# A change to a kernel

A Trainium2 kernel in raw Bass. Each change is traced through the code before it is run; then its result is given, and at the end why.

## The inputs

From the reference program:

~~~python
D_MODEL = 1024
BATCH = 1
SEQ = 512
DEPTH = 2
CHUNK = 64
Q_BLOCK = 128
EPS = 1e-6
NEG_INF = -1e30
MLA_HEADS = 8
QK_NOPE = 64
QK_ROPE = 32
V_HEAD = 64
Q_LORA = 256
KV_LORA = 128
ROPE_THETA = 10000.0
MLA_WIDTH = MLA_HEADS * V_HEAD
POOL_WINDOWS = (2, 4, 8, 16)
POOL_GROUPS = 4
POOL_GROUP_DIM = 64
POOL_WIDTH = POOL_GROUPS * POOL_GROUP_DIM
POOL_MAX_WIN = 16
SGU_BLOCK = 128
SGU_GROUPS = 4
SGU_GROUP_DIM = 64
SGU_WIDTH = SGU_GROUPS * SGU_GROUP_DIM
CONV_K = 3
CONV_WIDTH = 256
N_BRANCH = 4
D_FF = ((8 * D_MODEL + 3 * 256 - 1) // (3 * 256)) * 256
IN_SIZES = (Q_LORA, KV_LORA, QK_ROPE, POOL_WIDTH, SGU_WIDTH, SGU_WIDTH,
            CONV_WIDTH, CONV_WIDTH, CONV_WIDTH, N_BRANCH * D_MODEL)
IN_WIDTH = sum(IN_SIZES)
N_A = DEPTH // 2
N_B = DEPTH - N_A
LEFT_CHUNKS = 8
BAND = (LEFT_CHUNKS + 1) * CHUNK
PAD = LEFT_CHUNKS * CHUNK
D_RNN = D_MODEL
LRU_BLOCKS = 8
LRU_BW = D_RNN // LRU_BLOCKS
CONV_W = 4
LRU_C = 8.0
N_HEADS = 16
HEAD_DIM = D_MODEL // N_HEADS
def setup_inputs(seed=0):
    out = dict(first_inputs(seed))
    for name, value in second_inputs(seed + 1).items():
        if name != "x":
            out[name + "_2"] = value
    return out
def setup_inputs(seed=0):
    import zlib
    import numpy as np
    out = dict(_drawn_inputs(seed))
    spreads = {}
    factors = {'g_cq': 6.738,
     'g_ckv': 4.102,
     'a_norm_2': 4.298,
     'a_conv_b_2': 3.94,
     'a_b_gate_2': 8.0,
     'kv_norm_2': 8.0,
     'k_norm_2': 8.0,
     'b_norm_2': 8.0,
     'b_q_norm_2': 8.0,
     'b_rel_bias_2': 8.0}
    for name, (base, spread) in spreads.items():
        noise = np.random.default_rng([zlib.crc32(name.encode()), seed]).standard_normal(out[name].shape)
        drawn = base * np.exp(spread * noise) if base else spread * noise
        out[name] = __import__('jax').numpy.asarray(drawn.astype(out[name].dtype))
    for name, factor in factors.items():
        out[name] = (out[name] * factor).astype(out[name].dtype)
    return out
~~~

## The kernel

This version passes the check below. Parts that the changes do not touch are left out, as marked.

~~~python
import concourse.bass as bass
from concourse import mybir
from contextlib import ExitStack
F32 = mybir.dt.float32
F32R = mybir.dt.float32r
ALU = mybir.AluOpType
ACT = mybir.ActivationFunctionType
AX = mybir.AxisListType
P = 128
S = 512
D = 1024
DT = D // P
# ... lines 13 to 21 left out
FFN_WINDOWS, FFN_PLAIN = 16, 2
FFN_PAIRS = FFN_WINDOWS - FFN_PLAIN
COPY_G, COPY_R1, COPY_V, COPY_R2 = range(4)
BANK_Q, BANK_G, BANK_V, BANK_R = 4, 5, 6, 7
WSLOTS = 4
# ... lines 27 to 81 left out
def build(nc, xT, w_all, vecs, cossin, win_fix, pool_w, sgu_wT, sgu_b, sgu_g, bias2, outT):
# ... lines 83 to 179 left out
    with ctx:
        ps = ctx.enter_context(nc.psum_tensor("ps", [P, 8, S], F32))
# ... lines 182 to 184 left out
        w_hi_ready, w_lo_ready, w_used, unit_out = sem("w_hi_ready"), sem("w_lo_ready"), sem("w_used"), sem("unit_out")
# ... lines 186 to 287 left out
        def window_unit(l, w, j=0):
            return first_units(l)["ffn"] + 8 + 3 * w + j
        def ffn_pair(l, w):
            return FFN_PAIRS * l + w - FFN_PLAIN
# ... lines 292 to 337 left out
        def _(eng):
# ... lines 339 to 362 left out
            def lows(a, b):
                first, last = -(-a // WSLOTS), b // WSLOTS
                for u in range(a, first * WSLOTS):
                    low(u, u % WSLOTS)
                with eng.Fori(first, last) as i:
                    for s in range(WSLOTS):
                        low(i * WSLOTS + s, s)
                for u in range(last * WSLOTS, b):
# ... lines 371 to 384 left out
            def low_gated(l, w):
                u, q = window_unit(l, w), ffn_pair(l, w)
# ... lines 387 to 433 left out
            for name, u0 in DOUBLE:
                lows(at, u0 + 4)
                pooled(name)
                at = u0 + 4
                if name.startswith("pre_ffn"):
                    l = int(name[-1])
                    lows(at, window_unit(l, FFN_PLAIN))
                    for w in range(FFN_PLAIN, FFN_WINDOWS):
                        low_gated(l, w)
                    at = window_unit(l, FFN_WINDOWS)
# ... lines 444 to 466 left out
        def _(act):
# ... lines 468 to 511 left out
            def tick_and_split(u0, tile):
                for k in range(DT):
                    tick(u0 + k)
# ... lines 515 to 598 left out
            for l in range(L1):
# ... lines 600 to 643 left out
                for k in range(2):
                    act.wait_ge(src_ready, SRC[f"sgu{l}"] + k + 1)
                    nc.scalar.activation(Y_hi[:, 6 + k, :], XS[:, k, :], ACT.Copy).then_inc(hi_ready, 1)
                for u in range(w0 + 14, w0 + U_IN):
                    tick(u)
                for h in range(H1):
                    slot(l, h)
                gate(l, H1 - 1, 0)
                for m, u in enumerate((U["ya"], U["ya"] + 1, U["ya"] + 2, None, U["ya"] + 3, None, None, None)):
                    if u is not None:
                        tick(u)
                    merge_hi(l, m)
                tick(U["out"])
                def post_square(name, u0, k):
                    norm_tile(name, lambda k: Dn[:, k, :], (unit_out, u0), k, None, None)
                def post_root(name, u0, src, ready):
                    nc.scalar.activation(hn[:, 0, 0:1], ones[:, 0:1], ACT.Sqrt)
                    if name.startswith("post_mix"):
                        tick(u0)
                    norm_tile(name, src, ready, DT - 1, None, None)
                    norm_root(name, D, by_token=True)
                    if name.startswith("post_ffn"):
                        tick(u0)
                    tick(u0 + 1)
                for k in range(1, U_OUT):
                    tick(U["out"] + k)
                    post_square(f"post_mix{l}", U["out"], k - 1)
                post_root(f"post_mix{l}", U["ffn"], lambda k: ps[:, (U["out"] + k) % 4, :], (w_used, U["out"]))
                norm(f"pre_ffn{l}", lambda k: X[:, k, :], (x_done, XDONE[f"post_mix{l}"]), D, True, H_dst)
                tick(U["ffn"] + 2)
                tick(U["ffn"] + 3)
                def swish(t, j):
                    e = t + l * FT
                    act.wait_ge(f_lin, e + 1)
                    nc.scalar.activation(fb[:, j % 2, :], fa[:, j % 2, :], ACT.Silu).then_inc(f_act, 1)
                def product_hi(t, j, y):
                    act.wait_ge(src_ready, SRC[f"ffn{l}"] + t + 1)
                    nc.scalar.activation(Y_hi[:, y, :], XS[:, j % 2, :], ACT.Copy).then_inc(hi_ready, 1)
                def tokens_split(k):
                    nc.scalar.activation(T_raw[:, 0:3:2, k, :], X[:, k, :].rearrange("p (h c) -> p h c", c=HS), ACT.Copy,
                                         scale=v(f"pre_ffn{l}", k)).then_inc(t_raw, 1)
                def hi_tokens(t):
                    act.wait_ge(t_sum, l + 1)
                    nc.scalar.activation(T_hi[:, t, :, :], T_raw[:, t, :, :], ACT.Copy).then_inc(t_hi, 1)
                def hi(u):
                    split_weights(u, u)
                def hi_second(w):
                    u = window_unit(l, w)
                    act.wait_ge(*loads(u, u))
                    nc.scalar.activation(w_hi[:, u % WSLOTS, S:UNIT], w_raw[:, u % WSLOTS, S:UNIT], ACT.Copy).then_inc(w_hi_ready, 1)
                def hi_sum(w, o, n):
                    act.wait_ge(g_sum, 4 * ffn_pair(l, w) + n)
                    nc.scalar.activation(G_hi[o][w % 2][:], G_raw[o][w % 2][:], ACT.Copy).then_inc(g_hi, 1)
                def copied(w, which):
                    u, q = window_unit(l, w), ffn_pair(l, w)
                    if which == COPY_G:
                        act.wait_ge(unit_out, u)
                        act.wait_ge(w_used, u + 1)
                    elif which == COPY_R1:
                        act.wait_ge(w_used, u + 2)
                    else:
                        act.wait_ge(g_mm, q * 4 + (1 if which == COPY_V else 2))
                    b = {COPY_G: BANK_G, COPY_V: BANK_V}.get(which, BANK_R)
                    nc.scalar.activation(g_copy_of(which), ps[:, b, 0:HS], ACT.Copy).then_inc(g_copy, 1)
                def gated(w):
                    t, y = 4 + w, 4 * ((1 + w // 4) % 2) + w % 4
                    act.wait_ge(f_lin, t + l * FT + 1)
                    nc.scalar.activation(fb[:, 1, :], fb[:, 0, :], ACT.Silu).then_inc(f_act, 1)
                def window(w):
                    last = w == FFN_WINDOWS - 1
                    copied(w, COPY_G)
                    if w > FFN_PLAIN:
                        product_hi(3 + w, 0, 4 * ((1 + (w - 1) // 4) % 2) + (w - 1) % 4)
                    copied(w, COPY_R1)
                    if last:
                        hi(window_unit(l, w, 3))
                    else:
                        hi_second(w + 1)
                    copied(w, COPY_V)
                    hi(window_unit(l, w, 4))
                    if not last:
                        hi_sum(w + 1, S1_, 1)
                        hi_sum(w + 1, S3_, 2)
                        hi(window_unit(l, w, 5))
                    copied(w, COPY_R2)
                    if not last:
                        hi_sum(w + 1, S2_, 3)
                        hi_sum(w + 1, S4_, 4)
                    gated(w)
                U0 = U["ffn"]
                for j in range(4):
                    swish(j, j)
                    if j < 3:
                        tick(U0 + 4 + j)
                    product_hi(j, j, j)
                    if j == 2:
                        tick(U0 + 7)
                    tokens_split(j)
                    if j == 3:
                        tick(U0 + 8)
                        tick(U0 + 9)
                swish(4, 4)
                tick(U0 + 10)
                product_hi(4, 4, 4)
                tick(U0 + 11)
                for t in (3, 0, 1, 2):
                    hi_tokens(t)
                hi_second(FFN_PLAIN)
                swish(5, 5)
                product_hi(5, 5, 5)
                hi(window_unit(l, FFN_PLAIN, 1))
                hi_sum(FFN_PLAIN, S1_, 1)
                hi_sum(FFN_PLAIN, S3_, 2)
                hi_sum(FFN_PLAIN, S2_, 3)
                hi_sum(FFN_PLAIN, S4_, 4)
                hi(window_unit(l, FFN_PLAIN, 2))
                for w in range(FFN_PLAIN, FFN_WINDOWS):
                    window(w)
                product_hi(19, 0, 3)
                if l == 0:
                    act.wait_ge(lru_vec, 1)
                    nc.scalar.activation(sp[:, 8:16], sp[:, 0:8], ACT.Exp).then_inc(lru_act, 1)
                    act.wait_ge(lru_act, 1)
                    nc.scalar.activation(sp[:, 16:24], sp[:, 8:16], ACT.Ln, bias=1.0).then_inc(lru_act, 1)
                for j in (4, 5):
                    tick(U0 + 48 + 2 * j)
                    tick(U0 + 49 + 2 * j)
                    swish(16 + j, j)
                    product_hi(16 + j, j, j)
                for m in range(DT):
                    tick(U0 + 60 + m)
                    if m:
                        post_square(f"post_ffn{l}", U0 + U_FFN - DT, m - 1)
                post_root(f"post_ffn{l}", (l + 1) * U_LAYER, lambda k: Dn[:, k, :], (unit_out, U["ffn"] + U_FFN - DT))
            norm("a_norm", lambda k: X[:, k, :], (x_done, XDONE["post_ffn1"]), D, True, H_dst)
            def rec_hi(k):
                act.wait_ge(src_ready, SRC["rec"] + k + 1)
                nc.scalar.activation(Y_hi[:, k, :], rec[:, k, :], ACT.Copy).then_inc(hi_ready, 1)
            def gates(q):
                if q % 2:
                    act.wait_ge(w_used, U_GATE[q // 2] + 1)
                else:
                    act.wait_ge(lru_mm, q // 2 + 1)
                for n in (2 * q, 2 * q + 1):
                    b = 4 + 2 * (n % 2)
                    nc.scalar.activation(lru_r[:, n, :], ps[:, b, :], ACT.Sigmoid, bias=v("a_bg", 2 * n))
                    i = nc.scalar.activation(lru_i[:, n, :], ps[:, b + 1, :], ACT.Sigmoid, bias=v("a_bg", 2 * n + 1))
                i.then_inc(lru_sig, 1)
            def tap(k):
                act.wait_ge(unit_out, U_REC[k] + 1)
                nc.scalar.activation(tapped(k), recp[:, k, 3:515], ACT.Identity, bias=v("a_conv_b", k), scale=v("a_conv", 24 + k)).then_inc(rec_tap, 1)
            def tanh(ns):
                act.wait_ge(lru_sig, max(ns) // 2 + 1)
                for n in ns:
                    nc.scalar.activation(lru_t[:, n, :], lru_r[:, n, :], ACT.Tanh, scale=sp[:, 32 + n:33 + n]).then_inc(lru_tanh, 1)
            def decay(ns):
                act.wait_ge(lru_tanh, max(ns) + 1)
                for n in ns:
                    nc.scalar.activation(lru_r[:, n, :], lru_r[:, n, :], ACT.Exp, scale=sp[:, 24 + n:25 + n]).then_inc(lru_exp, 1)
            def square(ns):
                for n in ns:
                    act.wait_ge(lru_exp, n + 1)
                    nc.scalar.activation(spare(n) if n >= 4 else lru_u[:, n, :], lru_r[:, n, :], ACT.Square).then_inc(lru_sq, 1)
            def sqrt(ns):
                for n in ns:
                    act.wait_ge(lru_sum, n + 1)
                    nc.scalar.activation(root_of(n), lru_t[:, n, :], ACT.Sqrt).then_inc(lru_root, 1)
            def gelu(n):
                act.wait_ge(gelu_in, n + 1)
                nc.scalar.activation(gelu_g[:, n, :], gelu_g[:, n, :], ACT.Gelu_apprx_tanh).then_inc(gelu_done, 1)
            def lru_hi(k):
                act.wait_ge(src_ready, SRC["lru"] + k + 1)
                nc.scalar.activation(Y_hi[:, k, :], spare(k), ACT.Copy).then_inc(hi_ready, 1)
            tick(B2 + 2)
            for k in range(3):
                tap(k)
            tick(B2 + 3)
            tick(B2 + 4)
            rec_hi(0)
            rec_hi(1)
            tap(3)
            tick(B2 + 5)
            rec_hi(2)
            tap(4)
            tick(B2 + 6)
            rec_hi(3)
            tap(5)
            gates(0)
            tick(B2 + 7)
            rec_hi(4)
# ... lines 834 to 879 left out
            def mlp(n, U0):
# ... lines 881 to 915 left out
                def window(i, w, last=False):
# ... lines 917 to 920 left out
                    if last:
# ... lines 922 to 929 left out
                    if not last:
# ... lines 931 to 1036 left out
        def _(pe):
# ... lines 1038 to 1042 left out
            def unit(u, c, out, xh, xl, tiles, free, ready=None, squares=None, step=1, made=lo_ready, by_half=False):
                pe.wait_ge(w_lo_half if by_half else w_lo_ready, u + 1)
                if free is not None:
                    pe.wait_ge(unit_out, free)
                s = c % WSLOTS
                for k in range(tiles):
                    if squares:
                        squares(k)
                    if ready is not None:
                        pe.wait_ge(made, ready + (step * (k + 1)))
                    if by_half and k == tiles // 2:
                        pe.wait_ge(w_lo_ready, u + 1)
                    m = three(out, w_hi[:, s, k * P:(k + 1) * P], w_lo[:, s, k * P:(k + 1) * P], xh(k), xl(k), k == 0, k == tiles - 1)
                m.then_inc(w_used, 1)
# ... lines 1057 to 1066 left out
            def in_pairs(u0, xh, xl, made, ready):
                for u in (u0, u0 + 1):
                    pe.wait_ge(w_lo_ready, u + 1)
                    pe.wait_ge(unit_out, u - 3)
                for k in range(DT):
                    pe.wait_ge(made, ready + k + 1)
                    first = product(u0, k, xh, xl)
                    second = product(u0 + 1, k, xh, xl)
# ... lines 1075 to 1077 left out
            def together(u0, n, xh, xl, ready, summed, wide=5):
                for k in range(wide):
                    pe.wait_ge(hi_ready, ready + k + 1)
                    for u in range(u0, u0 + n):
# ... lines 1082 to 1086 left out
                    for u in range(u0, u0 + n):
                        low_product(u, k, xl)
                for u in (u0, u0 + 1):
# ... lines 1090 to 1094 left out
                product(u0, DT - 1, xh, xl).then_inc(w_used, 1)
                sum_eighth(summed)
                product(u0 + 1, DT - 1, xh, xl).then_inc(w_used, 1)
                for u in range(u0 + 2, u0 + n):
# ... lines 1099 to 1101 left out
            def join_late(u0, n, xh, xl, ready, wide=5, late=1):
                last = u0 + n - 1
                pe.wait_ge(w_lo_ready, last)
                pe.wait_ge(unit_out, last - 4)
                for k in range(wide):
                    pe.wait_ge(lo_ready, ready + k + 1)
                    for u in range(u0, last):
                        product(u, k, xh, xl)
                    if k == late:
                        pe.wait_ge(w_lo_ready, last + 1)
                        pe.wait_ge(unit_out, last - 3)
                        for q in range(late):
                            product(last, q, xh, xl)
                    if k >= late:
                        product(last, k, xh, xl)
                for u in range(u0, u0 + n):
                    for k in range(wide, DT):
                        if u == u0:
# ... lines 1120 to 1122 left out
            Hh, Hl = (lambda k: H_hi[:, k, :]), (lambda k: H_lo[:, k, :])
            Yh, Yl = (lambda k: Y_hi[:, k, :]), (lambda k: Y_lo[:, k, :])
            Mh, Ml = (lambda k: M_hi[:, k, :]), (lambda k: M_lo[:, k, :])
            def gemm(u0, n, xh, xl, tiles=8):
                for u in range(u0, u0 + n):
# ... lines 1128 to 1251 left out
            def slot(l, h):
# ... lines 1253 to 1263 left out
                def gate(b):
                    freed(l, O["g"][b])
                    unit(U["g"][b], U["g"][b], ps[:, bank(O["g"][b]), :], Hh, Hl, 8, None)
# ... lines 1267 to 1317 left out
            for l in range(L1):
                U = first_units(l)
                w0 = U["win"]
                if l:
                    together(w0, 4, Hh, Hl, SPLIT[f"pre_mix{l}"], f"pre_mix{l}")
                    unit(w0 + 4, w0 + 4, ps[:, (w0 + 4) % 4, :], Hh, Hl, DT, w0 + 1, by_half=True)
                else:
                    unit(w0, w0, ps[:, w0 % 4, :], Hh, Hl, 8, None, SPLIT[f"pre_mix{l}"])
                    gemm(w0 + 1, 2, Hh, Hl)
                    norm("pre_mix0")
                    gemm(w0 + 3, 2, Hh, Hl)
                norm(f"cq{l}")
                gemm(w0 + 5, 2, Hh, Hl)
                norm(f"ckv{l}")
                gemm(w0 + 7, 3, Hh, Hl)
# ... lines 1333 to 1338 left out
                gemm(w0 + 10, 2, Hh, Hl)
# ... lines 1340 to 1342 left out
                for g in (0, 1, 3, 2):
                    r = slice(64 * (g % 2), 64 * (g % 2) + 64)
                    m = MM(ps[r, POOL_BANK[g], :], poolw[r, g // 2, :], (SA, SB)[g % 2][r, g // 2, 16:528], start=True, stop=True)
                m.then_inc(br_mm, 1)
                gemm(w0 + 12, 1, Hh, Hl)
                pe.wait_ge(br_vec, 3 * l + 3)
                for g in range(4):
                    r = slice(64 * (g % 2), 64 * (g % 2) + 64)
                    for n in range(4):
                        m = MM(ps[r, 5 + g // 2, n * P:(n + 1) * P], vnT[:, n, g * 64:(g + 1) * 64], sguw[:, g, :], start=True, stop=True)
                m.then_inc(br_mm, 1)
                gemm(w0 + 13, 1, Hh, Hl)
                pe.wait_ge(lo_ready, SPLIT[f"pool{l}"] + 2)
                project(l, w0 + QK0, 0, 1)
                gemm(w0 + a_unit(14), 2, Hh, Hl)
                u = w0 + UV1
                pe.wait_ge(w_lo_ready, u + 1)
                pe.wait_ge(out_free, N_OUT1 * l + 2)
                for i in range(4):
                    t = slice(i * P, (i + 1) * P)
                    o = ps[:, bank(2 + i), :]
                    MM(o, C_hi[:, 2, t], w_hi[:, u % 4, 0:S], start=True, stop=False)
                    MM(o, C_hi[:, 2, t], w_lo[:, u % 4, 0:S], start=False, stop=False)
                    m = MM(o, C_lo[:, 2, t], w_hi[:, u % 4, 0:S], start=False, stop=True)
                m.then_inc(w_used, 1)
                for h in range(H1):
                    slot(l, h)
                attended(l)
                uo = U["out"]
                in_pairs(uo, Mh, Ml, merged_lo, DT * l)
                gemm(uo + 2, U_OUT - 2, Mh, Ml)
                post_norm(2 * l, f"post_mix{l}")
                together(U["ffn"], 4, Hh, Hl, SPLIT[f"pre_ffn{l}"], f"pre_ffn{l}")
                def slot_part(u, a):
                    n = u % WSLOTS
                    return w_hi[:, n, a * S:(a + 1) * S], w_lo[:, n, a * S:(a + 1) * S]
                def sum_part(w, o):
                    return G_hi[o][w % 2][:], G_lo[o][w % 2][:]
                def window(w):
                    u, q = window_unit(l, w), ffn_pair(l, w)
                    def half_down(d):
                        b, y0 = (U["ffn"] + 2 * (w % 2) + d) % 4, 4 * ((w // 4) % 2)
                        if d == 0:
                            pe.wait_ge(unit_out, u)
                            if w % 4 == 0:
                                pe.wait_ge(lo_ready, SPLIT[f"ffn{l}"] + w + 4)
                        pe.wait_ge(w_lo_ready if d else w_lo_half, u + 3)
                        wh, wl = slot_part(u + 2, d)
                        for k in range(4):
                            r = slice(k * P, (k + 1) * P)
                            m = three(ps[:, b, :], wh[:, r], wl[:, r], Y_hi[:, y0 + k, :], Y_lo[:, y0 + k, :], k == 0, k == 3)
                        m.then_inc(w_used if d else g_dmm, 1)
                    if w < FFN_PLAIN:
                        for j in range(2):
                            unit(u + j, u + j, ps[:, 4 + 2 * w + j, :], Hh, Hl, 8, U["ffn"] + 3)
                        half_down(0)
                        half_down(1)
                        return
                    pe.wait_ge(w_lo_half, u + 2)
                    if w == FFN_PLAIN:
                        pe.wait_ge(unit_out, u - 1)
                        pe.wait_ge(t_lo_v, 4 * l + 4)
                    else:
                        pe.wait_ge(g_c, 2 * q)
                    half_product(BANK_Q, *slot_part(u + 1, 1), *half_of_h(4, 0))
                    pe.wait_ge(w_lo_ready, u + 1)
                    half_product(BANK_G, *slot_part(u, 1), *tokens(3)).then_inc(w_used, 1)
                    pe.wait_ge(unit_out, u)
# ... lines 1411 to 1426 stand in the diff
                for w in range(FFN_WINDOWS):
                    window(w)
                for u in range(u0 + 56, u0 + 60):
                    unit(u, u, ps[:, u % 4, :], Hh, Hl, 8, u - 3)
                for m in range(DT):
                    u = u0 + 60 + m
                    unit(u, u, ps[:, u % 4, :], Yh, Yl, 6, u - 3, None if m else SPLIT[f"ffn{l}"] + 16)
                post_norm(2 * l + 1, f"post_ffn{l}")
            together(B2, 4, Hh, Hl, SPLIT["a_norm"], "a_norm")
            def rec_unit(k):
                unit(U_REC[k], U_REC[k], ps[:, (B2 + k) % 4, :], Hh, Hl, 8, B2 + k - 3, by_half=k == 4)
            def gelu_unit(n):
                if n < 4:
                    pe.wait_ge(unit_out, U_REC[4 + (n - B2) % 4] + 1)
                else:
                    pe.wait_ge(gelu_in, n - 3)
                unit(U_GELU[n], U_GELU[n], ps[:, n % 4, :], Hh, Hl, 8, None)
            def gates(q):
                u = U_GATE[q // 2]
                pe.wait_ge(w_lo_ready, u + 1)
                if q:
                    pe.wait_ge(lru_sig, q)
                else:
                    pe.wait_ge(std_ready, NORMS["a_norm"][0] + 1)
                    pe.wait_ge(src_ready, SRC["rec"] + 4)
                for n in (2 * q, 2 * q + 1):
                    pe.wait_ge(lo_ready, SPLIT["rec"] + n + 1)
                    for e in range(2):
                        c0 = (2 * (n % 4) + e) * P
                        m = three(ps[:, 4 + 2 * (n % 2) + e, :], w_hi[:, u % 4, c0:c0 + P], w_lo[:, u % 4, c0:c0 + P], Y_hi[:, n, :], Y_lo[:, n, :], True, True)
                m.then_inc(w_used if q % 2 else lru_mm, 1)
            for k in (4, 5, 6):
                rec_unit(k)
            gates(0)
            rec_unit(7)
            gates(1)
            gelu_unit(0)
            gates(2)
            gelu_unit(1)
            gates(3)
            for n in range(2, DT):
                gelu_unit(n)
            join_late(UAO, 3, Yh, Yl, SPLIT["lru"])
            gemm(UAO + 3, DT - 3, Yh, Yl)
            def mlp(n, U0):
                def slot_part(c, a):
                    s = c % WSLOTS
                    return w_hi[:, s, a * S:(a + 1) * S], w_lo[:, s, a * S:(a + 1) * S]
                def sum_part(w, o):
                    return E_hi[:, w % 2, o, :], sums_of(E_lo, w, o)[:, 0, :]
                def down(c, a, b, y0, start=True, stop=True):
                    wh, wl = slot_part(c, a)
                    for k in range(4):
                        r = slice(k * P, (k + 1) * P)
                        m = three(ps[:, b, :], wh[:, r], wl[:, r], Y_hi[:, y0 + k, :], Y_lo[:, y0 + k, :], start and k == 0, stop and k == 3)
                    return m
                def window(i, w, plain=False, first=False):
                    u, q = pair_unit(U0, i, w), pair_at(n, i, w)
                    c, y0 = U0, down_tile(w, 0)
                    later = not isinstance(q, int) or q > 0
                    def half_down(d):
                        j = 2 + d // 2
                        if d == 0:
                            pe.wait_ge(unit_out, u)
                            if w % 2 == 0:
                                pe.wait_ge(lo_ready, i * 8 + (SPLIT[f"mlp{n}"] + 4 + 2 * w))
                        pe.wait_ge(w_lo_ready if d % 2 else w_lo_half, u + j + 1)
                        down(c + j, d % 2, d, y0).then_inc(w_used if d % 2 else d_mm, 1)
                    if plain:
                        for j in range(2):
                            unit(u + j, c + j, ps[:, (BANK_Q, BANK_G)[j], :], Hh, Hl, 8, u - 2 if w else None)
                        for d in range(4):
                            half_down(d)
                        return
                    pe.wait_ge(w_lo_half, u + 2)
# ... lines 1502 to 1517 left out
                    half_down(0)
# ... lines 1519 to 1526 left out
                    half_down(1)
# ... lines 1528 to 1532 left out
                    half_down(2)
                    half_down(3)
                for j in range(4):
                    unit(U0 + j, U0 + j, ps[:, (U0 + j) % 4, :], Hh, Hl, 8, U0 + j - 3, None if j else SPLIT[f"mlp_in{n}"])
# ... lines 1537 to 1545 left out
                for j in range(2):
                    unit(u + j, u + j, ps[:, (BANK_Q, BANK_G)[j], :], Hh, Hl, 8, u - 1)
                pe.wait_ge(unit_out, u)
                pe.wait_ge(w_lo_half, u + 3)
                down(u + 2, 0, 0, 0, stop=False)
                pe.wait_ge(w_lo_ready, u + 3)
                down(u + 2, 1, 1, 0, stop=False).then_inc(w_used, 1)
                pe.wait_ge(lo_ready, SPLIT[f"mlp{n}"] + 32)
                for c, banks in ((u + 3, (2, 3)), (u + 4, (BANK_Q, BANK_G)), (u + 5, (0, 1))):
# ... lines 1555 to 1557 left out
                    down(c, 0, banks[0], 4, start=c < u + 5).then_inc(d_mm, 1)
                    pe.wait_ge(w_lo_ready, c + 1)
                    down(c, 1, banks[1], 4, start=c < u + 5).then_inc(w_used, 1)
# ... lines 1561 to 1587 left out
            unit(UK, UK, ps[:, UK % 4, :], Hh, Hl, 8, UK - 1, SPLIT["kv_norm"])
# ... lines 1589 to 1594 left out
            for t in range(1, 8):
                if t >= 4:
                    pe.wait_ge(hn_sq, t - 3)
                unit(UK + t, UK + t, ps[:, t % 4, :], Hh, Hl, 8, UK + t - 3 if t < 4 else None, squares=between(t))
            for half in range(2):
                for q in range(4):
# ... lines 1601 to 1607 left out
                    for k in range(2):
# ... lines 1609 to 1615 left out
                        for i in range(4):
                            t = slice(i * P, (i + 1) * P)
                            first, last = q == 0 and k == 0, q == 3 and k == 1
# ... lines 1619 to 1621 left out
                            m = MM(o, H_lo[:, 2 * q + k, t], wh, start=False, stop=last)
                    m.then_inc(w_used, 1)
            for t in range(8):
# ... lines 1625 to 1630 left out
                unit(UQ + t, UQ + t, ps[:, 4 + t % 2, :], Hh, Hl, 8, None, SPLIT["b_norm"] if t == 0 else None, squares=between(8 + t))
# ... lines 1632 to 1644 left out
        def _(dve):
# ... lines 1646 to 1767 left out
            def freed(last=False):
                dve.sem_inc(out_free, 1)
                if last:
# ... lines 1771 to 1863 left out
            for l in range(L1):
# ... lines 1865 to 1946 left out
                    link(VE.tensor_copy(V1[:, i_, :], ps[:, bank(2 + i_), :]))
                    freed(i_ == 3)
                for h in range(H1):
                    slot(l, h)
                attended(l)
                for k in range(U_OUT - 1):
                    copy_out(U["out"] + k, Dn[:, k, :])
                    if k:
                        add_squares(f"post_mix{l}", k - 1)
                add_squares(f"post_mix{l}", DT - 2)
                dve.sem_inc(sq_added, 1)
                dve.wait_ge(sq_ready, NORMS[f"post_mix{l}"][1] + DT)
                copy_out(U["out"] + DT - 1, Dn[:, DT - 1, :])
                post_norm(2 * l, f"post_mix{l}", f"pre_ffn{l}", f"pre_ffn{l}")
                U0 = U["ffn"]
                def y_low(t, j, y):
                    k0 = SPLIT[f"ffn{l}"] + t + 1
                    dve.wait_ge(src_ready, SRC[f"ffn{l}"] + t + 1)
                    dve.wait_ge(hi_ready, k0)
                    VE.tensor_tensor(Y_lo[:, y, :], XS[:, j % 2, :], f(Y_hi[:, y, :]), ALU.subtract).then_inc(lo_ready, 1)
                    dve.wait_ge(lo_ready, k0)
                def tile(t, u, bg, bu, y):
                    j = t
                    dve.wait_ge(w_used, u + 1)
                    VE.tensor_tensor(fa[:, j % 2, :], ps[:, bg, :], RS[:], ALU.mult).then_inc(f_lin, 1)
                    dve.wait_ge(f_lin, l * FT + t + 1)
                    dve.sem_inc(unit_out, 1)
                    dve.wait_ge(w_used, u + 2)
                    dve.wait_ge(f_act, l * FT + t + 1)
                    link(VE.tensor_tensor(XS[:, j % 2, :], fb[:, j % 2, :], ps[:, bu, :], ALU.mult))
                    dve.sem_inc(unit_out, 1)
                    VE.tensor_tensor(XS[:, j % 2, :], XS[:, j % 2, :], RS[:], ALU.mult).then_inc(src_ready, 1)
                    y_low(t, j, y)
                def plain(t, u, y):
                    tile(t, u, u % 4, (u + 1) % 4, y)
                def down(w, d):
                    m, b = 2 * (w % 4) + d, (U0 + 2 * (w % 2) + d) % 4
                    if d:
                        dve.wait_ge(w_used, window_unit(l, w, 3))
                    else:
                        dve.wait_ge(g_dmm, FFN_WINDOWS * l + w + 1)
                    by, n = (unit_out, window_unit(l, w, 1)) if d else (g_dout, FFN_WINDOWS * l + w + 1)
                    if w < 4:
                        VE.tensor_copy(Dn[:, m, :], ps[:, b, :]).then_inc(by, 1)
                    else:
                        VE.tensor_tensor(Dn[:, m, :], Dn[:, m, :], ps[:, b, :], ALU.add).then_inc(by, 1)
                    if not d:
                        dve.wait_ge(by, n)
                def weight_sum(w, o):
                    u, q = window_unit(l, w), ffn_pair(l, w)
                    second, first = u % WSLOTS, (u + 1) % WSLOTS
                    a21, a22 = w_raw[:, second, 0:S], w_raw[:, second, S:UNIT]
                    a11, a12 = w_raw[:, first, 0:S], w_raw[:, first, S:UNIT]
                    g = {n: G_raw[n][w % 2][:] for n in (S1_, S2_, S4_, S3_)}
                    if q:
                        dve.wait_ge(g_mm, 4 * (q - 1) + {S1_: 1, S3_: 0, S2_: 2, S4_: 3}[o] if q > 1 or o != S3_ else 1)
                    if o == S1_:
                        dve.wait_ge(*loads(u, u))
                        x = VE.tensor_tensor(g[S1_], a21, a22, ALU.add)
                    elif o == S3_:
                        dve.wait_ge(*loads(u + 1, u + 1))
                        x = VE.tensor_tensor(g[S3_], a11, a21, ALU.subtract)
                    elif o == S2_:
                        dve.wait_ge(g_sum, 4 * q + 1)
                        x = VE.tensor_tensor(g[S2_], g[S1_], a11, ALU.subtract)
                    else:
                        dve.wait_ge(g_sum, 4 * q + 3)
                        x = VE.tensor_tensor(g[S4_], a12, g[S2_], ALU.subtract)
# ... lines 2015 to 2021 stand in the diff
                    y_low(t, 0, y)
                def window(w):
                    u, q, last = window_unit(l, w), ffn_pair(l, w), w == FFN_WINDOWS - 1
                    dve.wait_ge(g_copy, 4 * q + 2)
                    VE.tensor_tensor(fa[:, 0, 0:HS], ps[:, BANK_Q, 0:HS], g_copy_of(COPY_R1), ALU.add).then_inc(g_c, 1)
# ... lines 2027 to 2034 stand in the diff
                    dve.wait_ge(g_mm, 4 * q + 3)
# ... lines 2036 to 2047 stand in the diff
                plain(2, U0 + 4, 2)
                token_sums(l, 1)
                plain(3, U0 + 6, 3)
                token_sums(l, 2)
                tile(4, window_unit(l, 0), 4, 5, 4)
                token_sums(l, 3)
                down(0, 0)
                down(0, 1)
                dve.wait_ge(unit_out, window_unit(l, 0, 3))
                low_tokens(l, 3, 1)
                low_tokens(l, 0, 2)
                weight_sum(FFN_PLAIN, S1_)
                tile(5, window_unit(l, 1), 6, 7, 5)
                low_tokens(l, 1, 3)
                weight_sum(FFN_PLAIN, S3_)
                weight_sum(FFN_PLAIN, S2_)
                weight_sum(FFN_PLAIN, S4_)
                down(1, 0)
                down(1, 1)
                dve.wait_ge(unit_out, window_unit(l, 1, 3))
                low_tokens(l, 2, 4)
                if l == 0:
                    link(VE.tensor_scalar(sp[:, 24:32], v("a_lam", 0, 8), -1.0, None, ALU.mult))
                    link(VE.tensor_tensor(sp[:, 0:8], sp[:, 24:32], v("a_lam", 0, 8), ALU.min))
                    VE.tensor_scalar(sp[:, 32:40], sp[:, 24:32], 0.0, None, ALU.max).then_inc(lru_vec, 1)
                    dve.wait_ge(lru_vec, 1)
                for w in range(FFN_PLAIN, FFN_WINDOWS):
                    window(w)
                plain(20, U0 + 56, 4)
                plain(21, U0 + 58, 5)
                for m in range(DT):
                    u = U0 + 60 + m
                    if m == DT - 1:
                        add_squares(f"post_ffn{l}", m - 1)
                    dve.wait_ge(w_used, u + 1)
                    VE.tensor_tensor(Dn[:, m, :], Dn[:, m, :], ps[:, u % 4, :], ALU.add).then_inc(unit_out, 1)
                    dve.wait_ge(unit_out, u + 1)
                    if 0 < m < DT - 1:
                        add_squares(f"post_ffn{l}", m - 1)
                dve.sem_inc(sq_added, 1)
                if l == 0:
                    dve.wait_ge(lru_act, 2)
                    link(VE.tensor_tensor(sp[:, 24:32], sp[:, 16:24], sp[:, 32:40], ALU.add))
                    link(VE.tensor_scalar(sp[:, 32:40], sp[:, 24:32], 8.0, None, ALU.mult))
                    VE.tensor_scalar(sp[:, 24:32], sp[:, 32:40], -1.0, None, ALU.mult).then_inc(lru_vec, 1)
                    dve.wait_ge(lru_vec, 2)
                post_norm(2 * l + 1, f"post_ffn{l}", *(("a_norm", "a_norm") if l == L1 - 1 else (f"pre_mix{l + 1}", f"pre_mix{l + 1}")))
            def rec_out(k):
                dve.wait_ge(w_used, U_REC[k] + 1)
                VE.tensor_tensor(recp[:, k, 3:515], ps[:, (B2 + k) % 4, :], RS[:], ALU.mult).then_inc(unit_out, 1)
                dve.wait_ge(unit_out, U_REC[k] + 1)
                if k == 7:
                    dve.sem_inc(unit_out, 1)
            def conv(k):
                dve.wait_ge(rec_tap, k + 1)
                for j in (2, 1):
                    link(VE.scalar_tensor_tensor(tapped(k), recp[:, k, j:j + S], v("a_conv", 8 * j + k), tapped(k), ALU.mult, ALU.add))
                VE.scalar_tensor_tensor(rec[:, k, :], recp[:, k, 0:S], v("a_conv", k), tapped(k), ALU.mult, ALU.add).then_inc(src_ready, 1)
                dve.wait_ge(src_ready, SRC["rec"] + k + 1)
            def rec_lo(k):
                lo_of("rec", k, Y_lo[:, k, :], rec[:, k, :], Y_hi[:, k, :])
            def gelu_out(n):
                dve.wait_ge(w_used, U_GELU[n] + 1)
                VE.tensor_tensor(gelu_g[:, n, :], ps[:, n % 4, :], RS[:], ALU.mult).then_inc(gelu_in, 1)
                dve.wait_ge(gelu_in, n + 1)
                dve.sem_inc(unit_out, 1)
                if n == 1:
                    dve.sem_inc(unit_out, 1)
# ... lines 2116 to 2197 left out
            def mlp(n, U0):
# ... lines 2199 to 2249 left out
                def down(i, w, d):
                    m = 4 * (w % 2) + d
                    if d % 2:
                        dve.wait_ge(w_used, pair_unit(U0, i, w, 2 + d // 2) + 1)
                    else:
                        dve.wait_ge(d_mm, down_half(n, i, w, d))
                    VE.tensor_tensor(X[:, m, :], X[:, m, :], ps[:, d, :], ALU.add).then_inc(unit_out if d % 2 else d_out, 1)
                def downs_end(i, w):
                    dve.wait_ge(d_out, half_out(n, i, w, 0))
                    down(i, w, 2)
                    down(i, w, 3)
                    dve.wait_ge(d_out, half_out(n, i, w, 2))
                    dve.wait_ge(unit_out, pair_unit(U0, i, w, 4))
                def window(i, w, last=False):
                    c11(i, w)
                    if not last:
                        weight_sum(i, w + 1, S1_)
                        weight_sum(i, w + 1, S2_)
                    down(i, w, 0)
                    if not last:
# ... lines 2270 to 2273 left out
                    down(i, w, 1)
# ... lines 2275 to 2278 left out
                    down(i, w, 2)
                    low(i, w, 1)
                    down(i, w, 3)
# ... lines 2282 to 2294 left out
                down(0, 0, 0)
                down(0, 0, 1)
# ... lines 2297 to 2305 left out
                down(0, 1, 0)
                down(0, 1, 1)
# ... lines 2308 to 2314 left out
                window(QUARTERS - 1, 0, last=True)
# ... lines 2316 to 2407 left out
def lay_out(inp):
# ... lines 2409 to 2415 left out
    def unit(parts):
        u = np.zeros((P, UNIT), np.float32)
        at = 0
        for b in parts:
            u[:, at:at + b.shape[1]] = b
            at += b.shape[1]
        units.append(u)
# ... lines 2423 to 2425 left out
    for l in range(L1):
# ... lines 2427 to 2450 left out
        gate, up, down = inp["w_ffn_gate"][l], inp["w_ffn_up"][l], inp["w_ffn_down"][l]
        for j in range(4):
            unit(column(gate, cols(j * P))), unit(column(up, cols(j * P)))
        for n in range(FFN_WINDOWS):
            both = (gate, up) if n < FFN_PLAIN else (up, gate)
# ... lines 2456 to 2458 left out
            unit(column(down, cols(m * P), k4) + column(down, cols((m + 1) * P), k4))
        for j in (20, 21):
            unit(column(gate, cols(j * P))), unit(column(up, cols(j * P)))
        for m in range(DT):
            unit(column(down, cols(m * P), range(16, 22)))
# ... lines 2464 to 2472 left out
    def mlp(l):
        up, down = inp["w_up_2"][l], inp["w_down_2"][l]
        def downs(e, ms):
            for m in ms:
                unit(column(down, cols(m * P), range(4 * e, 4 * e + 4)) + column(down, cols((m + 1) * P), range(4 * e, 4 * e + 4)))
# ... lines 2478 to 2485 left out
        for m in (6, 7):
            unit(column(down, cols(m * P), range(4 * STAGES - 8, 4 * STAGES)))
# ... lines 2488 to 2543 left out
~~~

## The check

Each version is built for the chip and then run in the instruction-level simulator with its race detector on. The run must end, and the outputs must be finite and agree with the reference within bounds. A version can fail by a data race, a semaphore race, a deadlock, NaN or inf, wrong values, a read of memory that it has not written, or a refusal by the build. The simulator fills memory that was never written with NaN and refuses most reads of bytes that still belong to an earlier tile.

## Change 1, to the kernel above

~~~diff
--- before.py
+++ after.py
@@ -1411,16 +1411,16 @@
                     half_product(BANK_R, *slot_part(u + 1, 0), *half_of_h(0, 0)).then_inc(w_used, 1)
                     pe.wait_ge(w_lo_ready, u + 2)
                     half_product(BANK_V, *sum_part(w, S1_), *tokens(0)).then_inc(g_mm, 1)
-                    half_down(0)
                     pe.wait_ge(g_lo, 3 * q + 2)
                     pe.wait_ge(g_copy, 4 * q + 2)
                     half_product(BANK_R, *sum_part(w, S2_), *tokens(1), fresh=False).then_inc(g_mm, 1)
                     pe.wait_ge(g_lo, 3 * q + 3)
                     pe.wait_ge(g_copy, 4 * q + 3)
                     half_product(BANK_V, *sum_part(w, S4_), *half_of_h(4, 1), fresh=False).then_inc(g_mm, 1)
-                    half_down(1)
                     pe.wait_ge(g_copy, 4 * q + 4)
                     half_product(BANK_R, *sum_part(w, S3_), *tokens(2), fresh=False).then_inc(g_mm, 1)
+                    half_down(0)
+                    half_down(1)
                 u0 = U["ffn"]
                 for u in range(u0 + 4, u0 + 8):
                     unit(u, u, ps[:, u % 4, :], Hh, Hl, 8, u - 3, by_half=u == u0 + 4)
@@ -2015,7 +2015,7 @@
                     x.then_inc(g_sum, 1)
                 def finish(w):
                     t, y = 4 + w, 4 * ((1 + w // 4) % 2) + w % 4
-                    dve.wait_ge(unit_out, window_unit(l, w, 3))
+                    dve.wait_ge(unit_out, window_unit(l, w, 2))
                     dve.wait_ge(f_act, l * FT + t + 1)
                     link(VE.tensor_tensor(XS[:, 0, :], fb[:, 1, :], fa[:, 1, :], ALU.mult))
                     VE.tensor_tensor(XS[:, 0, :], XS[:, 0, :], RS[:], ALU.mult).then_inc(src_ready, 1)
@@ -2027,8 +2027,6 @@
                     if not last:
                         weight_sum(w + 1, S1_)
                         weight_sum(w + 1, S3_)
-                    down(w, 0)
-                    if not last:
                         weight_sum(w + 1, S2_)
                         weight_sum(w + 1, S4_)
                     dve.wait_ge(g_copy, 4 * q + 4)
@@ -2036,12 +2034,13 @@
                     VE.tensor_tensor(fa[:, 0, HS:S], ps[:, BANK_V, 0:HS], g_copy_of(COPY_R2), ALU.add).then_inc(g_c, 1)
                     dve.wait_ge(g_c, 2 * q + 2)
                     VE.tensor_tensor(fb[:, 0, :], fa[:, 0, :], RS[:], ALU.mult).then_inc(f_lin, 1)
-                    down(w, 1)
-                    dve.wait_ge(unit_out, u + 1)
                     dve.wait_ge(g_mm, 4 * q + 4)
                     VE.tensor_tensor(fa[:, 1, HS:S], ps[:, BANK_R, 0:HS], g_copy_of(COPY_V), ALU.add).then_inc(unit_out, 1)
                     VE.tensor_tensor(fa[:, 1, 0:HS], ps[:, BANK_R, 0:HS], g_copy_of(COPY_G), ALU.add).then_inc(unit_out, 1)
                     finish(w)
+                    down(w, 0)
+                    down(w, 1)
+                    dve.wait_ge(unit_out, u + 3)
                 plain(0, U0, 0)
                 plain(1, U0 + 2, 1)
                 token_sums(l, 0)
~~~

### Trace

1. The hunks in order.
- PE: `half_down(0)` and `half_down(1)` move to the end of the gated window, after the four `g_mm` products. They touch banks (U0 + 2*(w%2) + d)%4, `g_dmm`, `w_used`, `Y_hi`/`Y_lo` and the weight slot of u+2.
- DVE `finish`: the wait on `unit_out` drops from u+3 to u+2.
- DVE window, first part: `down(w, 0)` and the second `if not last:` go, so the four `weight_sum` calls share one branch.
- DVE window, second part: `down(w, 1)` and `wait_ge(unit_out, u + 1)` leave their place. Both downs now follow `finish(w)`, then comes `dve.wait_ge(unit_out, u + 3)`.

2. Counts on entry to w=2, the first gated window (l=0). `window_unit` gives u = U0+8+6 = U0+14. Before the loop, `tile(5, window_unit(l, 1), ...)` adds two and `down(1, 1)` adds one, and `dve.wait_ge(unit_out, window_unit(l, 1, 3))` confirms U0+14. So `unit_out` = u at entry.

3. PE at w=2. The G product takes `w_used` to u+1 and the R product to u+2. The V, R, V, R products raise `g_mm` from 4q to 4q+4 with q=0. Does any of the four need a down? Their printed waits are `g_lo` and `g_copy`, and no down result is among them. ACT's printed copies wait on `w_used` u+1 and u+2, then on `g_mm` 1 and 2, so the chain runs. `half_down(0)` has its `unit_out >= u` already and raises `g_dmm`. `half_down(1)` raises `w_used` to u+3, the value `down(w, 1)` awaits.

4. Do the downs read overwritten `Y` tiles? Window w reads y0 = 4*((w//4)%2), while `finish(w)` produces for the other half. At w=4 the reads are y 4..7 and the new tile is y=0. The readers of y=0 are windows 0..3, and DVE passed `down(3, 1)` with its `w_used` wait before reaching `finish(4)`. The tile order is therefore sound, were the loop to reach it.

5. `unit_out` within w=2 on DVE. The V sum raises `g_c`, and `f_lin` is raised after it. After `g_mm >= 4*q + 4`, the two adds into `fa[:, 1, ...]` bring the count to u+1 and u+2. `finish` waits for u+2, which covers both adds from the same engine, and `f_act` comes from ACT's `gated(2)`, which waits only on `f_lin`. The multiply and `src_ready` can run. The lowered constant agrees with the new order.

6. The end of `finish(2)` is `y_low(t, 0, y)` with t=6. It executes `dve.wait_ge(hi_ready, k0)` with k0 = SPLIT+7. Who supplies that increment? In ACT, `product_hi(3 + w, ...)` yields tile 6 when w=3. It stands in ACT's `window(3)`, after `copied(w, COPY_G)`; nothing in ACT's `window(2)` makes tile 6.

7. `copied(3, COPY_G)` begins with `act.wait_ge(unit_out, u)`, where u is now window_unit(l,3) = U0+17, which is the u+3 of window 2. DVE stands at U0+16. The third increment comes from `down(2, 1)`, whose target is `by = unit_out` for d=1. That call now follows `finish(2)` on the same DVE queue.

8. Can anything break this circle? `down(2, 0)` raises `g_dout`, not `unit_out`, and is also behind `finish`. PE's own window 3 issues its Q and G products, then meets `pe.wait_ge(unit_out, u)` at U0+17 and stops. In the printed code of this phase `unit_out` is raised only by DVE, and `hi_ready` for FFN tiles only by ACT's in-order `product_hi`. The circle is DVE waiting for `hi_ready`, ACT waiting for `unit_out`, and the raising instruction queued behind DVE's wait. Before the change `down(w, 1)` preceded the two adds, so the count reached u+3 before `y_low`.

9. Is a race met sooner? In window 2 the V and R banks are still guarded by `g_copy` and `g_mm`. The down banks 0 and 1 are separate from 4..7, and the downs read them only after `g_dmm` and `w_used`. `weight_sum(3, ...)` keeps its own `loads`, `g_mm` and `g_sum` waits. The slot of u+2 is read later than before, and its release at `w_used` u+3 moves with it. The w_hi writer's release wait sits in `split_weights`, whose lines are left out. No printed line shows an unordered access before the stop.

10. Weighing: the circle depends on no timing and closes in the first gated window of layer 0. Bank use, tile reuse and counts otherwise hold. The forecast is a hang: DVE in `y_low` for tile 6, ACT in `copied(3, COPY_G)`, and PE at `unit_out` U0+17.

Verdict before the run: it deadlocks (chance of passing: 2 in 100).

### Result

The version deadlocked.

~~~text
DeadlockException: Deadlock detected!
simulate(): machine quiescent with 41 timeline(s) still parked — deadlock:
  core 0 I-21299: parked on SemWait { wait: SyncWait { sync_type: semaphore, id: 132, ant_name: Some("hi_ready"), wait_mode: sem_ge_imm, wait_value: Some(36), wait_reg: None }, receive_overhead_ns: 7 }
  core 0 I-2440: parked on SemWait { wait: SyncWait { sync_type: semaphore, id: 107, ant_name: Some("unit_out"), wait_mode: sem_ge_imm, wait_value: Some(94), wait_reg: None }, receive_overhead_ns: 4 }
  core 0 I-25929: parked on SemWait { wait: SyncWait { sync_type: semaphore, id: 106, ant_name: Some("w_used"), wait_mode: sem_ge_reg, wait_value: None, wait_reg: Some("SP_tmp_172") }, receive_overhead_ns: 0 }
  core 0 I-388: parked on SemWait { wait: SyncWait { sync_type: semaphore, id: 104, ant_name: Some("w_hi_ready"), wait_mode: sem_ge_imm, wait_value: Some(98), wait_reg: None }, receive_overhead_ns: 8 }
  core 0 I-8071: parked on SemWait { wait: SyncWait { sync_type: semaphore, id: 107, ant_name: Some("unit_out"), wait_mode: sem_ge_imm, wait_value: Some(94), wait_reg: None }, receive_overhead_ns: 29 }
[cut]
~~~

## Trying a fix

Steps 6 to 8 found this fault. I-21299, at `hi_ready` 36, fits `y_low` for tile 6; the parks at `unit_out` 94 fit `copied(3, COPY_G)` and PE's window 3, with 94 = U0+17. The third increment must come before `finish(w)`, whose wait must then count it.

~~~diff
--- before.py
+++ after.py
@@ -2016,5 +2016,5 @@
                 def finish(w):
                     t, y = 4 + w, 4 * ((1 + w // 4) % 2) + w % 4
-                    dve.wait_ge(unit_out, window_unit(l, w, 2))
+                    dve.wait_ge(unit_out, window_unit(l, w, 3))
                     dve.wait_ge(f_act, l * FT + t + 1)
                     link(VE.tensor_tensor(XS[:, 0, :], fb[:, 1, :], fa[:, 1, :], ALU.mult))
@@ -2035,11 +2035,11 @@
                     dve.wait_ge(g_c, 2 * q + 2)
                     VE.tensor_tensor(fb[:, 0, :], fa[:, 0, :], RS[:], ALU.mult).then_inc(f_lin, 1)
+                    down(w, 0)
+                    down(w, 1)
+                    dve.wait_ge(unit_out, u + 1)
                     dve.wait_ge(g_mm, 4 * q + 4)
                     VE.tensor_tensor(fa[:, 1, HS:S], ps[:, BANK_R, 0:HS], g_copy_of(COPY_V), ALU.add).then_inc(unit_out, 1)
                     VE.tensor_tensor(fa[:, 1, 0:HS], ps[:, BANK_R, 0:HS], g_copy_of(COPY_G), ALU.add).then_inc(unit_out, 1)
                     finish(w)
-                    down(w, 0)
-                    down(w, 1)
-                    dve.wait_ge(unit_out, u + 3)
                 plain(0, U0, 0)
                 plain(1, U0 + 2, 1)
~~~

`unit_out` reaches u+3 before `y_low`, so ACT can make the awaited tile; PE keeps both half downs last, and the four sums stay together. Leaving the downs behind `finish` would let PE's unit U0+58, waiting for `unit_out` U0+55, reuse the bank of `down(15, 0)` too early, were the loop to reach it. With the downs first, U0+54 already covers them. The remaining risk is a left-out weight wait tied to the later `w_used` u+3, which seems small. Chance of passing: 90 in 100.

The patched version passed the check.

The run confirms that the circle is gone and no race shows in the simulator; the patched version was not run on a chip. The patch cures the fault. It keeps PE's half downs last and the four weight sums together, but restores DVE's downs before the adds, so the adds and `finish(w)` wait for PE's half downs. "must come before `finish(w)`" is too strong: issuing `product_hi(4 + w, ...)` after `gated(w)` also opens the circle.

## Why change 1 failed

The deciding rule is the code's queue order: a wait cannot be met by an instruction queued behind it. Before the change `down(w, 1)` stood ahead of the two adds and `finish(w)`, so its increment was never behind `y_low`. The Trainium skill's PSUM page calls the ScalarE and VectorE queues strict FIFO, so a chip would hang too.

The trace in hindsight. The forecast was right; steps 6 to 8 decided it.

Step 3 is incomplete where it calls `g_lo` and `g_copy` the printed waits of the four products: `pe.wait_ge(w_lo_ready, u + 2)` stands before the first V product. It is no down result either, so the step's conclusion holds.

Step 9 is false in its words "The down banks 0 and 1": with U0 = 77, taken from the message, w=2 gives banks 1 and 2, still apart from 4..7.

Step 10 is false in "Bank use, tile reuse and counts otherwise hold": unit u0+58 waits only for u0+55, which the adds of window 15 reach before `down(15, 0)`, and both use bank (U0+2)%4. The patched version closes this by putting both downs before the adds: `down(15, 1)`, which follows `down(15, 0)`, then raises u0+54. No run tested this point alone.

Step 9 also looks for the `w_hi` writer's release wait in the wrong place. After window 2 the next `w_hi` write into the slot of u+2 is the one for unit u+6, made by the printed `hi_second(4)` in ACT's `window(3)`. It follows `copied(3, COPY_R1)`, which waits for `w_used` u+5, so the later read of the slot is covered there. The `w_lo` writer's waits are on left-out lines; the patched version passed with the later read.

To carry over. When a consumer that raises a semaphore is moved behind another call on the same in-order queue, follow each wait inside that call to the engine that meets it and check what that engine waits for first. Then recheck later waits of the form `u - 3`, since the same count may now be reached before the bank is read.
